# A change to a kernel

A Trainium2 kernel in Tile for eight cores. Each change is traced through the code before it is run; then its result is given, and at the end why.

## The inputs

From the reference program:

~~~python
D_MODEL = 2048
BATCH = 1
SEQ = 256
DEPTH = 1
HEAD_DIM = 128
ATTN_Q_HEADS = 16
ATTN_KV_HEADS = 4
ATTN_GROUP = ATTN_Q_HEADS // ATTN_KV_HEADS
IDX_HEADS = 16
IDX_DIM = 64
TOPK_MAX = 256
Q_BLOCK = 128
RET_HEADS = 8
RET_QK_DIM = 128
RET_V_DIM = 256
RET_CHUNK = 128
ROPE_BASE = 10000.0
D_FF = 4 * D_MODEL
EPS = 1e-6
ATTN_W = ATTN_Q_HEADS * HEAD_DIM
KV_W = ATTN_KV_HEADS * HEAD_DIM
IDX_Q_W = IDX_HEADS * IDX_DIM
RET_QK_W = RET_HEADS * RET_QK_DIM
RET_V_W = RET_HEADS * RET_V_DIM
IN_SPLITS = (ATTN_W, KV_W, KV_W, IDX_Q_W, IDX_DIM, IDX_HEADS,
             RET_QK_W, RET_QK_W, RET_V_W, RET_V_W, D_MODEL, D_MODEL)
D_IN = ATTN_W + 2 * KV_W + IDX_Q_W + IDX_DIM + IDX_HEADS + 2 * RET_QK_W + 2 * RET_V_W + 2 * D_MODEL
kernel_name = "hybrid_dsa_retention_gated_block"
_drawn_inputs = setup_float32
def setup_float32(seed: int = 0) -> dict:
    key = jax.random.key(0)
    ks = jax.random.split(key, 14)
    def w(k, shape, fan_in):
        return jax.random.normal(k, shape, jnp.float32) * fan_in ** -0.5
    def gain(k, shape):
        return 1.0 + 0.02 * jax.random.normal(k, shape, jnp.float32)
    return {
        "x": jax.random.normal(ks[0], (BATCH, SEQ, D_MODEL), jnp.float32),
        "ln1_g": gain(ks[1], (DEPTH, D_MODEL)),
        "w_in": w(ks[2], (DEPTH, D_MODEL, D_IN), D_MODEL),
        "q_norm_g": gain(ks[3], (DEPTH, HEAD_DIM)),
        "k_norm_g": gain(ks[4], (DEPTH, HEAD_DIM)),
        "ret_gn_g": gain(ks[5], (DEPTH, RET_V_W)),
        "ret_gn_b": 0.02 * jax.random.normal(ks[6], (DEPTH, RET_V_W), jnp.float32),
        "w_up_attn": w(ks[7], (DEPTH, ATTN_W, D_MODEL), ATTN_W),
        "w_up_ret": w(ks[8], (DEPTH, RET_V_W, D_MODEL), RET_V_W),
        "w_out": w(ks[9], (DEPTH, D_MODEL, D_MODEL), D_MODEL),
        "ln2_g": gain(ks[10], (DEPTH, D_MODEL)),
        "w_ff1": w(ks[11], (DEPTH, D_MODEL, D_FF), D_MODEL),
        "w_ff2": w(ks[12], (DEPTH, D_FF, D_MODEL), D_FF),
    }
def setup_float32(seed=0):
    import zlib
    import numpy as np
    out = dict(_drawn_inputs(seed))
    spreads = {}
    factors = {'ln1_g': 2.672,
     'q_norm_g': 8.0,
     'k_norm_g': 8.0,
     'ret_gn_g': 8.0,
     'ret_gn_b': 8.0,
     'ln2_g': 9.87}
    for name, (base, spread) in spreads.items():
        noise = np.random.default_rng([zlib.crc32(name.encode()), seed]).standard_normal(out[name].shape)
        drawn = base * np.exp(spread * noise) if base else spread * noise
        out[name] = __import__('jax').numpy.asarray(drawn.astype(out[name].dtype))
    for name, factor in factors.items():
        out[name] = (out[name] * factor).astype(out[name].dtype)
    return out
def setup_inputs():
    return {k: jnp.asarray(v).astype(jnp.bfloat16) for k, v in setup_float32(0).items()}
~~~

## The kernel

This version passes the check below. Lines that stand in the diff are not repeated here, as marked.

~~~python
import numpy as np
from concourse import bass, mybir
BF = mybir.dt.bfloat16
F32 = mybir.dt.float32
ACTF = mybir.ActivationFunctionType
ALU = mybir.AluOpType
AX = mybir.AxisListType
G8 = [list(range(8))]
D = 2048
EPS = 1e-6
NEG = -1e30
O_AQ, O_AK, O_AV, O_IQ, O_IK, O_IW = 0, 2048, 2560, 3072, 4096, 4160
O_RQ, O_RK, O_RV, O_RG, O_GA, O_GB = 4176, 5200, 6224, 8272, 10320, 12368
SCALE = 128 ** -0.5
def input_shard_spec():
    return {}
def _tables():
    pos = np.arange(256, dtype=np.float64)
    inv = 10000.0 ** (-np.arange(0, 128, 2, dtype=np.float64) / 128)
    ang = pos[:, None] * inv[None]
    cs = np.stack([np.cos(ang), np.sin(ang)], 1)
    rot = np.zeros((8, 256, 2, 2, 64), np.float32)
    for h in range(8):
        lg = np.log(1.0 - 2.0 ** (-5.0 - h))
        gq = np.exp(lg * pos)
        gk = np.exp(-lg * pos) * SCALE
        rot[h, :, :, 0] = cs * gq[:, None, None]
        rot[h, :, :, 1] = cs * gk[:, None, None]
    s = np.arange(128)
    tri = (s[None, :] >= s[:, None]).astype(np.float32)
    con = np.concatenate([np.eye(128, dtype=np.float32), tri, np.ones((128, 128), np.float32), tri], 1)
    ca = np.zeros((8, 32, 256), np.float32)
    for c in range(8):
        for t in range(2):
            for i in range(16):
                ca[c, t * 16 + i] = np.where(np.arange(256) <= t * 128 + 16 * c + i, 0.0, NEG)
    return rot, con, ca
def kernel(tc, ins, outs):
    nc = tc.nc
    V, S, P, T, Y = nc.vector, nc.scalar, nc.gpsimd, nc.tensor, nc.sync
    rot_np, con_np, ca_np = _tables()
    rot_d = nc.inline_tensor(rot_np, name="rot_tab")
    con_d = nc.inline_tensor(con_np, name="con_tab")
    ca_d = nc.inline_tensor(ca_np, name="ca_tab")
    pid = nc.partition_id()
    c256 = pid * 256
# ... lines 47 to 52 stand in the diff
    w_o = ins["w_out"][0].rearrange("(k p) n -> p k n", p=128)
    w_1 = ins["w_ff1"][0].rearrange("(k p) n -> p k n", p=128)
# ... lines 55 to 70 stand in the diff
        e_a = ap.tile([128, 8, 2, 256], BF, name="e_a")
# ... lines 72 to 140 stand in the diff
                for t in range(2):
                    T.transpose(ptx[:, k4, t * 128:(t + 1) * 128], xt[:, t, k * 128:(k + 1) * 128], idb[:])
            for k4 in range(4):
# ... lines 144 to 180 stand in the diff
        for t in range(2):
            T.transpose(pti[:, t * 128:(t + 1) * 128], iqk[:, t, 0:128], idf)
# ... lines 183 to 188 stand in the diff
                pl = pa.tile([128, 512], F32, name="pl", tag="pa")
                T.matmul(pl[:, 0:n], iqT[h * 64:(h + 1) * 64, t * 128:(t + 1) * 128], ikT[h * 64:(h + 1) * 64, 0:n], start=True, stop=True)
                if h == 0:
                    ts(sc[:, t, 0:n], pl[:, 0:n], 0.0, iwt[:, t, 0:1], ALU.max, ALU.mult)
                else:
# ... lines 194 to 212 stand in the diff
            xin = psr[t][:, 0:256].rearrange("p (q h d) -> p q h d", q=2, h=2)
            t1 = wk.tile([128, 2, 2, 64], F32, name="rt1", tag="f256", bufs=6)
            t2 = wk.tile([128, 2, 2, 64], F32, name="rt2", tag="f256", bufs=6)
            for h in range(2):
                V.scalar_tensor_tensor(t1[:, :, h], xin[:, :, h], r[:, t:t + 1], rot[:, t, 0], ALU.mult, ALU.mult)
                V.scalar_tensor_tensor(t2[:, :, h], xin[:, :, h], r[:, t:t + 1], rot[:, t, 1], ALU.mult, ALU.mult)
# ... lines 219 to 273 stand in the diff
        T.matmul(py[:, 1], inn[:, 256:384], rv[:, 1], start=False, stop=True)
        orb = cp.tile([128, 2, 256], BF, name="orb")
        for t in range(2):
            st = wk.tile([128, 6], F32, name="st", tag="st")
            V.bn_stats(st[:], py[:, t])
            mv = wk.tile([128, 2], F32, name="mv", tag="mv")
            V.bn_aggr(mv[:], st[:])
            rsd = wk.tile([128, 1], F32, name="rsd", tag="rsd")
            ts(mv[:, 1:2], mv[:, 1:2], EPS, 0.0, ALU.add, ALU.add)
            P.tensor_tensor(rsd[:], mv[:, 1:2], mh[:, 0:1], ALU.pow)
            yn = wk.tile([128, 256], F32, name="yn", tag="f256", bufs=6)
# ... lines 285 to 290 stand in the diff
                T.transpose(pto[:, f, t * 128:(t + 1) * 128], orb[:, t, f * 128:(f + 1) * 128], idb[:])
        orT = cp.tile([128, 2, 256], BF, name="orT")
        V.tensor_copy(orT[:], pto[:])
        send(e_r[:], orT[:], repeat="R p f t -> S p R f t")
        pta = pt.tile([128, 6, 128], BF, name="pta", tag="pt")
        for h in range(3):
            for t in range(2):
# ... lines 298 to 381 stand in the diff
            px = pm.tile([128, 2, 128], F32, name="px", tag="pm")
# ... lines 383 to 394 stand in the diff
                T.matmul(pss2[:, t:t + 1], x2q[:, ct, hs[t]], onesb[:], start=(ct == 0), stop=(ct == 1))
# ... lines 396 to 433 stand in the diff
                T.matmul(pz[:], e_h[t][:, k // 8, k % 8], w2[k // 16][:, k % 16], start=(k == 0), stop=(k == 63))
            ob = cp.tile([128, 256], BF, name=f"ob{t}")
            V.scalar_tensor_tensor(ob[:], pz[:], r2[:, t:t + 1], x2k[:, t], ALU.mult, ALU.add)
            send(e_o[t], ob[:], repeat="R p f -> S p R f")
            Y.dma_start(out_d[t * 128:(t + 1) * 128, :], e_o[t].rearrange("p r f -> p (r f)"))
        cc2_cm.__exit__(None, None, None)
~~~

## The check

Each version is built for the chip and then run in the instruction-level simulator with its race detector on. The run must end, and the outputs must be finite and agree with the reference within bounds. A version can fail by a data race, a semaphore race, a deadlock, NaN or inf, wrong values, a read of memory that it has not written, or a refusal by the build. The simulator fills memory that was never written with NaN and refuses most reads of bytes that still belong to an earlier tile. Tile gives a tile its slot at its first write; tiles of one tag take their slots in the order in which the code first writes them, while other ready work may be reordered; a deadlock over slots is found when the kernel is built. The race detector takes semaphore waits and drains, with what follows from them, as order. Queue order serves between TensorE's matmuls and transposes, except in the row-tile case below; on another engine it does not order a compute instruction's write after an earlier compute instruction's read, whatever the distance. It also counts as data races, when nothing orders them, two engines on one PSUM bank and 32-partition quadrant, reads included; two matmuls from different row tiles of one tiling mode into one bank and quadrant; and two Pool instructions in which different Q7 cores both read or both write the same 16 partitions, the cores being counted from each operand's start partition. A wait on an engine's compute instruction covers its earlier compute instructions. Most reads of SBUF or PSUM bytes last written under another tensor's name are refused, padding included.

## Change 1, to the kernel above

~~~diff
--- before.py
+++ after.py
@@ -47,6 +47,7 @@
     c128 = pid * 128
     kvo = (pid // 2) * 128
     x_d = ins["x"][0]
+    xv = x_d.rearrange("(t p) d -> p t d", p=128)
     w_in = ins["w_in"][0].rearrange("(k p) n -> p k n", p=128)
     w_ua = ins["w_up_attn"][0].rearrange("(k p) n -> p k n", p=128)
     w_ur = ins["w_up_ret"][0].rearrange("(k p) n -> p k n", p=128)
@@ -55,16 +56,26 @@
     w_2 = ins["w_ff2"][0].rearrange("(k p) n -> p k n", p=128)
     out_d = outs[0][0]
     ds = bass.ds
+    SYNC = mybir.DependencyInfo(mybir.DependencyClass.Sync, mybir.DependencyReason.DATA)
+    hist = []
+    def load(out, in_, lag=3, slow=False):
+        i = Y.dma_start(out, in_, allow_slow_non_contiguous=slow)
+        if len(hist) >= lag:
+            tc.add_manual_dep(i.ins, hist[-lag].ins.name, SYNC, reason="bounded loads in flight")
+        hist.append(i)
     def ts(out, in0, s1, s2, op0, op1):
         return V.tensor_scalar(out, in0, s1, s2, op0, op1)
+    def mul(out, in0, s1):
+        return V.tensor_scalar(out, in0, s1, 0.0, ALU.mult, ALU.add)
     with (
         tc.sbuf_pool(name="cst", bufs=1) as cp,
         tc.sbuf_pool(name="agb", bufs=1) as ap,
         tc.sbuf_pool(name="wk", bufs=2) as wk,
-        tc.sbuf_pool(name="w2", bufs=1) as wp2,
+        tc.sbuf_pool(name="wgt", bufs=1) as wp,
         tc.psum_pool(name="pm", bufs=4) as pm,
         tc.psum_pool(name="pt", bufs=2) as pt,
         tc.psum_pool(name="pa", bufs=2) as pa,
+        tc.manual_schedule(engines={mybir.EngineType.PE, mybir.EngineType.SP}),
     ):
         e_b = ap.tile([128, 2, 256], BF, name="e_b")
         e_r = ap.tile([128, 8, 2, 256], BF, name="e_r", tag="e_ro")
@@ -72,69 +83,88 @@
         e_m = [ap.tile([128, 8, 2, 128], BF, name=f"e_m{h}") for h in range(2)]
         e_x = [ap.tile([128, 8, 2, 128], BF, name=f"e_x{h}") for h in range(2)]
         e_s = ap.tile([128, 8, 2], F32, name="e_s")
-        rs_o = ap.tile([16, 2, 256], F32, name="rs_o")
+        rs_o = ap.tile([32, 256], F32, name="rs_o")
         sc = ap.tile([128, 2, 256], F32, name="sc")
-        lp = wp2
-        xt = lp.tile([128, 2, D], BF, name="xt", tag="sE")
-        xv = x_d.rearrange("(t p) d -> p t d", p=128)
-        con = cp.tile([128, 512], F32, name="con")
-        g1t = cp.tile([128, 16], BF, name="g1t")
-        for j in range(2):
-            Y.dma_start(xt[:, :, j * 1024:(j + 1) * 1024], xv[:, :, j * 1024:(j + 1) * 1024])
-        S.dma_start(con[:], con_d[:])
-        S.dma_start(g1t[:], ins["ln1_g"][0].rearrange("(k p) -> p k", p=128), allow_slow_non_contiguous=True)
-        wi = lp.tile([128, 16, 194], BF, name="wi")
-        Y.dma_start(wi[:, :, 0:128], w_in[:, :, ds(O_IQ + c128, 128)])
-        Y.dma_start(wi[:, :, 128:192], w_in[:, :, O_IK:O_IK + 64])
-        Y.dma_start(wi[:, :, 192:194], w_in[:, :, ds(O_IW + pid * 2, 2)], allow_slow_non_contiguous=True)
-        wr = lp.tile([128, 16, 512], BF, name="wr", tag="sA")
-        Y.dma_start(wr[:, :, 0:128], w_in[:, :, ds(O_RQ + c128, 128)])
-        Y.dma_start(wr[:, :, 128:256], w_in[:, :, ds(O_RK + c128, 128)])
-        Y.dma_start(wr[:, :, 256:512], w_in[:, :, ds(O_RV + c256, 256)])
-        rot = cp.tile([128, 2, 2, 2, 64], F32, name="rot", tag="c4")
-        for t in range(2):
-            S.dma_start(rot[:, t], rot_d[ds(pid, 1), t * 128:(t + 1) * 128].rearrange("o p a b d -> p (o a) b d"))
-        wa = lp.tile([128, 16, 512], BF, name="wa", tag="sB")
-        Y.dma_start(wa[:, :, 0:256], w_in[:, :, ds(O_AQ + c256, 256)])
-        Y.dma_start(wa[:, :, 256:384], w_in[:, :, ds(O_AK + kvo, 128)])
-        Y.dma_start(wa[:, :, 384:512], w_in[:, :, ds(O_AV + kvo, 128)])
-        wg = lp.tile([128, 16, 256], BF, name="wg", tag="sD")
-        Y.dma_start(wg[:], w_in[:, :, ds(O_RG + c256, 256)])
-        qkg = cp.tile([128, 2, 128], BF, name="qkg")
-        S.dma_start(qkg[:, 0], ins["q_norm_g"][0].partition_broadcast(128))
-        S.dma_start(qkg[:, 1], ins["k_norm_g"][0].partition_broadcast(128))
-        gn = cp.tile([128, 2, 256], BF, name="gn")
-        S.dma_start(gn[:, 0], ins["ret_gn_g"][0][ds(c256, 256)].partition_broadcast(128))
-        S.dma_start(gn[:, 1], ins["ret_gn_b"][0][ds(c256, 256)].partition_broadcast(128))
-        wab = lp.tile([128, 16, 2, 256], BF, name="wab", tag="sC")
-        Y.dma_start(wab[:, :, 0], w_in[:, :, ds(O_GA + c256, 256)])
-        Y.dma_start(wab[:, :, 1], w_in[:, :, ds(O_GB + c256, 256)])
-        xo = cp.tile([128, 2, 256], BF, name="xo", tag="c1a")
-        S.dma_start(xo[:], x_d[:, ds(c256, 256)].rearrange("(t p) d -> p t d", p=128))
-        g2t = cp.tile([128, 2], BF, name="g2t")
-        S.dma_start(g2t[:], ins["ln2_g"][0][ds(c256, 256)].rearrange("(k p) -> p k", p=128), allow_slow_non_contiguous=True)
-        wur = wp2.tile([128, 16, 256], BF, name="wur", tag="sU")
-        Y.dma_start(wur[:], w_ur[:, :, ds(c256, 256)])
-        wua = wp2.tile([128, 16, 256], BF, name="wua", tag="sV")
-        Y.dma_start(wua[:], w_ua[:, :, ds(c256, 256)])
-        wo = wp2.tile([128, 16, 256], BF, name="wo")
-        Y.dma_start(wo[:], w_o[:, :, ds(c256, 256)])
-        idf = con[:, 0:128]
-        m3 = con[:, 128:512]
+        cc_cm = tc.collective(
+            replica_groups=G8,
+            shared_outs=[rs_o[:], e_b[:], e_r[:], e_a[:], e_m[0][:], e_m[1][:], e_x[0][:], e_x[1][:], e_s[:]],
+            shared_ins=[sc[:]], sems=12)
+        cc = cc_cm.__enter__()
+        sem_i = [0]
+        def send(dst, src, **kw):
+            sm_ = cc.sems[sem_i[0]]
+            sem_i[0] += 1
+            n = cc.remote_dma_broadcast_einops(dst, src, remote_sem=sm_, **kw)
+            cc.wait_inc(sm_, n, acquire=[dst], acquire_for_writing=[src] if "reduce" in kw else [])
         idb = cp.tile([128, 128], BF, name="idb")
-        V.tensor_copy(idb[:], idf)
+        P.memset(idb[:], 0.0)
+        P.affine_select(out=idb[:], in_=idb[:], compare_op=ALU.not_equal, fill=1.0, base=0, pattern=[[-1, 128]], channel_multiplier=1)
         ones = cp.tile([128, 128], F32, name="ones")
         V.memset(ones[:], 1.0)
         onesb = cp.tile([128, 1], BF, name="onesb")
         V.memset(onesb[:], 1.0)
         mh = cp.tile([128, 3], F32, name="mh")
         V.memset(mh[:], -0.5)
+        g1r = cp.tile([16, 128], BF, name="g1r")
+        S.dma_start(g1r[:], ins["ln1_g"][0].rearrange("(k p) -> k p", p=128))
+        xt = wp.tile([128, 2, D], BF, name="xt", tag="sE")
+        wg = wp.tile([128, 16, 256], BF, name="wg", tag="sD")
+        for j in range(4):
+            load(xt[:, :, j * 512:(j + 1) * 512], xv[:, :, j * 512:(j + 1) * 512], lag=6)
+            load(wg[:, j * 4:(j + 1) * 4], w_in[:, j * 4:(j + 1) * 4, ds(O_RG + c256, 256)], lag=6)
+        wi = wp.tile([128, 16, 194], BF, name="wi")
+        load(wi[:, :, 192:194], w_in[:, :, ds(O_IW + pid * 2, 2)], slow=True, lag=5)
+        for j in range(2):
+            ks = slice(j * 8, j * 8 + 8)
+            load(wi[:, ks, 0:128], w_in[:, ks, ds(O_IQ + c128, 128)], lag=4)
+            load(wi[:, ks, 128:192], w_in[:, ks, O_IK:O_IK + 64], lag=4)
+        con = cp.tile([128, 512], F32, name="con")
+        load(con[:], con_d[:])
+        wr = wp.tile([128, 16, 512], BF, name="wr", tag="sA")
+        rot = cp.tile([128, 2, 2, 2, 64], F32, name="rot", tag="c4")
+        for j in range(2):
+            ks = slice(j * 8, j * 8 + 8)
+            load(wr[:, ks, 0:128], w_in[:, ks, ds(O_RQ + c128, 128)])
+            load(wr[:, ks, 128:256], w_in[:, ks, ds(O_RK + c128, 128)])
+            load(wr[:, ks, 256:512], w_in[:, ks, ds(O_RV + c256, 256)])
+            load(rot[:, j], rot_d[ds(pid, 1), j * 128:(j + 1) * 128].rearrange("o p a b d -> p (o a) b d"))
+        ca = cp.tile([32, 256], F32, name="ca")
+        load(ca[:], ca_d[ds(pid, 1)].rearrange("o p s -> (o p) s"))
+        wa = wp.tile([128, 16, 512], BF, name="wa", tag="sB")
+        qkg = cp.tile([128, 2, 128], BF, name="qkg")
+        gn = cp.tile([128, 2, 256], BF, name="gn")
+        for j in range(2):
+            ks = slice(j * 8, j * 8 + 8)
+            load(wa[:, ks, 0:256], w_in[:, ks, ds(O_AQ + c256, 256)])
+            load(wa[:, ks, 256:384], w_in[:, ks, ds(O_AK + kvo, 128)])
+            load(wa[:, ks, 384:512], w_in[:, ks, ds(O_AV + kvo, 128)])
+            load(qkg[:, j], ins["q_norm_g" if j == 0 else "k_norm_g"][0].partition_broadcast(128))
+            load(gn[:, j], ins["ret_gn_g" if j == 0 else "ret_gn_b"][0][ds(c256, 256)].partition_broadcast(128))
+        wab = wp.tile([128, 16, 2, 256], BF, name="wab", tag="sC")
+        for g, o in enumerate((O_GA, O_GB)):
+            for j in range(2):
+                ks = slice(j * 8, j * 8 + 8)
+                load(wab[:, ks, g], w_in[:, ks, ds(o + c256, 256)])
+        xo = cp.tile([128, 2, 256], BF, name="xo", tag="c1a")
+        load(xo[:], x_d[:, ds(c256, 256)].rearrange("(t p) d -> p t d", p=128))
+        g2t = cp.tile([128, 2], BF, name="g2t")
+        load(g2t[:], ins["ln2_g"][0][ds(c256, 256)].rearrange("(k p) -> p k", p=128), slow=True)
+        wur = wp.tile([128, 16, 256], BF, name="wur", tag="sU")
+        wua = wp.tile([128, 16, 256], BF, name="wua", tag="sV")
+        wo = wp.tile([128, 16, 256], BF, name="wo")
+        for w, d in ((wur, w_ur), (wua, w_ua), (wo, w_o)):
+            for j in range(2):
+                ks = slice(j * 8, j * 8 + 8)
+                load(w[:, ks], d[:, ks, ds(c256, 256)])
         g1f = cp.tile([128, 16], F32, name="g1f")
-        V.tensor_copy(g1f[:], g1t[:])
         V.memset(sc[:], 0.0)
-        hhl = lp.tile([128, 2, 16, 256], BF, name="hhl", tag="sH")
+        V.memset(rs_o[:], 0.0)
+        hhl = wp.tile([128, 2, 16, 256], BF, name="hhl", tag="sH")
         hh, hl = hhl[:, 0], hhl[:, 1]
-        for kq in range(4):
+        ptg = pa.tile([128, 16], BF, name="ptg", tag="pa")
+        T.transpose(ptg[:], g1r[:], idb[0:16, 0:16])
+        V.tensor_copy(g1f[:], ptg[:])
+        def trans_x(kq):
             ptx = pt.tile([128, 4, 256], BF, name="ptx", tag="pt")
             for k4 in range(4):
                 k = kq * 4 + k4
@@ -144,37 +174,65 @@
                 k = kq * 4 + k4
                 S.activation(hh[:, k], ptx[:, k4], ACTF.Copy, scale=g1f[:, k:k + 1])
                 V.scalar_tensor_tensor(hl[:, k], ptx[:, k4], g1f[:, k:k + 1], hh[:, k], ALU.mult, ALU.subtract)
+        class Proj:
+            def __init__(self, w, n, lo=False):
+                self.ps = [pm.tile([128, 512], F32, name="ps", tag="pm") for _ in range(2)]
+                self.w, self.n = w, n
+                self.todo = []
+                if lo:
+                    for j in range(2):
+                        self.todo += [(hh, k) for k in range(j * 8, j * 8 + 8)] + [(hl, k) for k in range(j * 8, j * 8 + 8)]
+                else:
+                    self.todo = [(hh, k) for k in range(16)]
+                self.i = 0
+            def run(self, cnt):
+                for _ in range(cnt):
+                    src, k = self.todo[self.i]
+                    for t in range(2):
+                        T.matmul(self.ps[t][:, 0:self.n], src[:, k, t * 128:(t + 1) * 128], self.w[:, k, 0:self.n],
+                                 start=(self.i == 0), stop=(self.i == len(self.todo) - 1))
+                    self.i += 1
+        g3 = Proj(wg, 256)
+        trans_x(0)
+        trans_x(1)
+        g3.run(4)
+        trans_x(2)
+        g3.run(4)
+        trans_x(3)
+        g3.run(8)
         ms = cp.tile([128, 2], F32, name="ms")
         for t in range(2):
-            junk = wk.tile([128, D], mybir.dt.bfloat16, name="junk", tag="junk", bufs=1)
+            junk = wk.tile([128, D], BF, name="junk", tag="junk", bufs=1)
             S.activation(junk[:], xt[:, t], ACTF.Square, scale=float(D) ** -0.5, accum_out=ms[:, t:t + 1])
         r = cp.tile([128, 2], F32, name="r")
         ts(ms[:], ms[:], EPS, 0.0, ALU.add, ALU.add)
         P.tensor_tensor(r[:], ms[:], mh[:, 0:2], ALU.pow)
         rh = cp.tile([128, 2], F32, name="rh")
-        ts(rh[:], r[:], 0.5, 0.0, ALU.mult, ALU.add)
+        mul(rh[:], r[:], 0.5)
         rr = cp.tile([128, 2], F32, name="rr")
         V.tensor_tensor(rr[:], r[:], r[:], ALU.mult)
-        def proj(w, n, lo=False):
-            res = []
-            for t in range(2):
-                ps = pm.tile([128, 512], F32, name="ps", tag="pm")
-                res.append(ps)
-            nn = 32 if lo else 16
-            for i in range(nn):
-                k = i % 16
-                src = hh if i < 16 else hl
-                for t in range(2):
-                    T.matmul(res[t][:, 0:n], src[:, k, t * 128:(t + 1) * 128], w[:, k, 0:n], start=(i == 0), stop=(i == nn - 1))
-            return res
-        psi = proj(wi, 194, lo=True)
+        idf = con[:, 0:128]
+        m3 = con[:, 128:512]
+        g1 = Proj(wi, 194, lo=True)
+        g1.run(32)
+        psi = g1.ps
         iqk = cp.tile([128, 2, 256], F32, name="iqk", tag="c2a")
         iwt = cp.tile([128, 2, 2], F32, name="iwt")
         for t in range(2):
             S.activation(iqk[:, t, 0:128], psi[t][:, 0:128], ACTF.Copy)
-            ts(iqk[:, t, 128:192], psi[t][:, 128:192], r[:, t:t + 1], 0.0, ALU.mult, ALU.add)
-            ts(iqk[:, t, 192:256], psi[t][:, 128:192], r[:, t:t + 1], 0.0, ALU.mult, ALU.add)
+            S.activation(iqk[:, t, 128:192], psi[t][:, 128:192], ACTF.Copy, scale=r[:, t:t + 1])
+            mul(iqk[:, t, 192:256], psi[t][:, 128:192], r[:, t:t + 1])
             V.tensor_copy(iwt[:, t], psi[t][:, 192:194])
+        psg = g3.ps
+        sg = cp.tile([128, 2, 256], F32, name="sg", tag="c2d")
+        for t in range(2):
+            u = wk.tile([128, 256], F32, name="u", tag="f256", bufs=6)
+            v_ = wk.tile([128, 256], F32, name="v_", tag="f256", bufs=6)
+            S.activation(u[:], psg[t][:, 0:256], ACTF.Tanh, scale=rh[:, t:t + 1])
+            S.activation(v_[:], psg[t][:, 0:256], ACTF.Copy, scale=rh[:, t:t + 1])
+            V.scalar_tensor_tensor(sg[:, t], u[:], 1.0, v_[:], ALU.add, ALU.mult)
+        g2 = Proj(wr, 512)
+        g2.run(4)
         iqT = cp.tile([128, 256], F32, name="iqT", tag="c1b")
         ikT = cp.tile([128, 256], F32, name="ikT")
         pti = pt.tile([128, 512], F32, name="pti", tag="pt")
@@ -183,6 +241,7 @@
             T.transpose(pti[:, 256 + t * 128:256 + (t + 1) * 128], iqk[:, t, 128:256], idf)
         S.activation(iqT[:], pti[:, 0:256], ACTF.Copy)
         V.tensor_copy(ikT[:], pti[:, 256:512])
+        g2.run(2)
         for t in range(2):
             n = 128 * (t + 1)
             for h in range(2):
@@ -194,19 +253,10 @@
                     tmp = wk.tile([128, 256], F32, name="stmp", tag="f256", bufs=6)
                     ts(tmp[:, 0:n], pl[:, 0:n], 0.0, iwt[:, t, 1:2], ALU.max, ALU.mult)
                     V.tensor_tensor(sc[:, t, 0:n], sc[:, t, 0:n], tmp[:, 0:n], ALU.add)
-        cc_cm = tc.collective(
-            replica_groups=G8,
-            shared_outs=[rs_o[:], e_b[:], e_r[:], e_a[:], e_m[0][:], e_m[1][:], e_x[0][:], e_x[1][:], e_s[:]],
-            shared_ins=[sc[:]], sems=11)
-        cc = cc_cm.__enter__()
-        sem_i = [0]
-        def send(dst, src, **kw):
-            s = cc.sems[sem_i[0]]
-            sem_i[0] += 1
-            n = cc.remote_dma_broadcast_einops(dst, src, remote_sem=s, **kw)
-            cc.wait_inc(s, n, acquire=[dst], acquire_for_writing=[src] if "reduce" in kw else [])
-        send(rs_o[:], sc[:], reduce="R (S i) t f -> S i t f", op=ALU.add)
-        psr = proj(wr, 512)
+        send(rs_o[0:16, 0:128], sc[:, 0, 0:128], reduce="R (S i) f -> S i f", op=ALU.add)
+        send(rs_o[16:32, :], sc[:, 1], reduce="R (S i) f -> S i f", op=ALU.add)
+        g2.run(10)
+        psr = g2.ps
         rqk = cp.tile([128, 2, 2, 2, 64], BF, name="rqk")
         rv = cp.tile([128, 2, 256], BF, name="rv")
         for t in range(2):
@@ -219,55 +269,40 @@
             V.tensor_tensor(rqk[:, t, :, 0], t1[:, :, 0], t2[:, :, 1], ALU.subtract)
             V.tensor_tensor(rqk[:, t, :, 1], t1[:, :, 1], t2[:, :, 0], ALU.add)
             S.activation(rv[:, t], psr[t][:, 256:512], ACTF.Copy, scale=r[:, t:t + 1])
-        work = cp.tile([16, 2, 256], F32, name="work", tag="c2c")
-        bsel = cp.tile([16, 2, 256], BF, name="bsel")
-        for t in range(2):
-            n = 128 * (t + 1)
-            cat = wk.tile([16, 256], F32, name=f"cat{t}", tag="cat", bufs=2)
-            S.dma_start(cat[:], ca_d[ds(pid, 1), t * 16:(t + 1) * 16].rearrange("o p s -> (o p) s"))
-            V.tensor_tensor(work[:, t], rs_o[:, t], cat[:], ALU.add)
-            m8 = cp.tile([16, 8], F32, name=f"m8_{t}")
-            for _ in range(8):
-                V.max(m8[:], work[:, t, 0:n])
-                V.match_replace(work[:, t, 0:n], m8[:], work[:, t, 0:n], -3e38)
-            bt = wk.tile([16, 256], F32, name=f"bt{t}", tag="f256", bufs=6)
-            ts(bt[:], work[:, t], -2e38, NEG, ALU.is_gt, ALU.mult)
-            V.tensor_tensor(bsel[:, t], bt[:], cat[:], ALU.add)
-        send(e_b[:], bsel[:], repeat="R i t f -> S (R i) t f")
-        psa = proj(wa, 512)
-        aqk = cp.tile([128, 2, 3, 128], BF, name="aqk")
-        av = cp.tile([128, 2, 128], BF, name="av")
-        for t in range(2):
-            sq = wk.tile([128, 3, 128], F32, name="sq", tag="sq")
-            S.activation(sq[:], psa[t][:, 0:384].rearrange("p (h d) -> p h d", h=3), ACTF.Square, scale=128 ** -0.5)
-            s3 = wk.tile([128, 3], F32, name="s3", tag="s3")
-            V.reduce_sum(s3[:], sq[:], axis=AX.X)
-            rn = wk.tile([128, 3], F32, name="rn", tag="rn")
-            ts(rn[:], s3[:], rr[:, t:t + 1], EPS, ALU.mult, ALU.add)
-            P.tensor_tensor(rn[:], rn[:], mh[:], ALU.pow)
-            ts(rn[:], rn[:], r[:, t:t + 1], 0.0, ALU.mult, ALU.add)
-            for h in range(3):
-                V.scalar_tensor_tensor(aqk[:, t, h], psa[t][:, h * 128:(h + 1) * 128], rn[:, h:h + 1], qkg[:, h // 2], ALU.mult, ALU.mult)
-            S.activation(av[:, t], psa[t][:, 384:512], ACTF.Copy, scale=r[:, t:t + 1])
+        work = cp.tile([32, 256], F32, name="work", tag="c1c")
+        bsel = cp.tile([32, 256], BF, name="bsel")
+        V.tensor_tensor(work[:], rs_o[:], ca[:], ALU.add)
+        m8 = cp.tile([32, 8], F32, name="m8")
+        for _ in range(8):
+            V.max(m8[:], work[:])
+            V.match_replace(work[:], m8[:], work[:], -3e38)
+        bt = wk.tile([32, 256], F32, name="bt", tag="f256", bufs=6)
+        ts(bt[:], work[:], -2e38, NEG, ALU.is_gt, ALU.mult)
+        V.tensor_tensor(bsel[:], bt[:], ca[:], ALU.add)
+        send(e_b[:], bsel[:], repeat="R (t i) f -> S (R i) t f", sizes={"t": 2})
+        g4 = Proj(wa, 512)
+        g4.run(4)
         ptr = pt.tile([128, 4, 128], BF, name="ptr", tag="pt")
         for q in range(2):
             for t in range(2):
                 T.transpose(ptr[:, q * 2 + t], rqk[:, t, q].rearrange("p h d -> p (h d)"), idb[:])
         rT = cp.tile([128, 2, 256], BF, name="rT")
         S.activation(rT[:], ptr[:].rearrange("p (q t) d -> p q (t d)", q=2), ACTF.Copy)
+        g4.run(2)
+        ptx2 = pt.tile([128, 2, 256], BF, name="ptx2", tag="pt")
+        rbc = cp.tile([128, 256], F32, name="rbc", tag="c1b")
+        prb = pa.tile([128, 512], F32, name="prb", tag="pa")
+        for t in range(2):
+            dg = wk.tile([128, 128], F32, name="dg", tag="dg")
+            mul(dg[:], idf, rh[:, t:t + 1])
+            T.matmul(prb[:, t * 128:(t + 1) * 128], ones[:], dg[:], start=True, stop=True)
+        V.tensor_copy(rbc[:], prb[:, 0:256])
         pin = pa.tile([128, 512], F32, name="pin", tag="pa")
         T.matmul(pin[:, 0:256], rT[:, 1, 0:128], rT[:, 0, 0:256], start=True, stop=True)
         T.matmul(pin[:, 256:384], rT[:, 1, 128:256], rT[:, 0, 128:256], start=True, stop=True)
         inn = cp.tile([128, 384], BF, name="inn")
         V.tensor_tensor(inn[:], pin[:, 0:384], m3, ALU.mult)
-        psg = proj(wg, 256)
-        sg = cp.tile([128, 2, 256], F32, name="sg", tag="c2d")
-        for t in range(2):
-            u = wk.tile([128, 256], F32, name="u", tag="f256", bufs=6)
-            v_ = wk.tile([128, 256], F32, name="v_", tag="f256", bufs=6)
-            S.activation(u[:], psg[t][:, 0:256], ACTF.Tanh, scale=rh[:, t:t + 1])
-            S.activation(v_[:], psg[t][:, 0:256], ACTF.Copy, scale=rh[:, t:t + 1])
-            V.scalar_tensor_tensor(sg[:, t], u[:], 1.0, v_[:], ALU.add, ALU.mult)
+        g4.run(4)
         py = pa.tile([128, 2, 256], F32, name="py", tag="pa")
         T.matmul(py[:, 0], inn[:, 0:128], rv[:, 0], start=True, stop=True)
         T.matmul(py[:, 1], inn[:, 128:256], rv[:, 0], start=True, stop=False)
@@ -285,6 +320,31 @@
             V.scalar_tensor_tensor(yn[:], py[:, t], mv[:, 0:1], gn[:, 0], ALU.subtract, ALU.mult)
             V.scalar_tensor_tensor(yn[:], yn[:], rsd[:], gn[:, 1], ALU.mult, ALU.add)
             V.tensor_tensor(orb[:, t], yn[:], sg[:, t], ALU.mult)
+        g4.run(6)
+        psa = g4.ps
+        aqk = cp.tile([128, 2, 3, 128], BF, name="aqk")
+        av = cp.tile([128, 2, 128], BF, name="av")
+        for t in range(2):
+            sq = wk.tile([128, 3, 128], F32, name="sq", tag="sq", bufs=1)
+            S.activation(sq[:], psa[t][:, 0:384].rearrange("p (h d) -> p h d", h=3), ACTF.Square, scale=128 ** -0.5)
+            s3 = wk.tile([128, 3], F32, name="s3", tag="s3")
+            V.reduce_sum(s3[:], sq[:], axis=AX.X)
+            rn = wk.tile([128, 3], F32, name="rn", tag="rn")
+            ts(rn[:], s3[:], rr[:, t:t + 1], EPS, ALU.mult, ALU.add)
+            P.tensor_tensor(rn[:], rn[:], mh[:], ALU.pow)
+            mul(rn[:], rn[:], r[:, t:t + 1])
+            for h in range(3):
+                V.scalar_tensor_tensor(aqk[:, t, h], psa[t][:, h * 128:(h + 1) * 128], rn[:, h:h + 1], qkg[:, h // 2], ALU.mult, ALU.mult)
+            S.activation(av[:, t], psa[t][:, 384:512], ACTF.Copy, scale=r[:, t:t + 1])
+        ug = cp.tile([128, 2, 2, 256], F32, name="ug", tag="c4")
+        def gate(g, ct, pg):
+            for k in range(16):
+                T.matmul(pg[:, ct], wab[:, k, g, ct * 128:(ct + 1) * 128], hh[:, k], start=(k == 0), stop=(k == 15))
+            tg = wk.tile([128, 256], F32, name="tg", tag="f256", bufs=6)
+            V.tensor_tensor(tg[:], pg[:, ct], rbc[:], ALU.mult)
+            S.activation(ug[:, g, ct], tg[:], ACTF.Tanh)
+        pg0 = pm.tile([128, 2, 256], F32, name="pg", tag="pm")
+        gate(0, 0, pg0)
         pto = pt.tile([128, 2, 256], BF, name="pto", tag="pt")
         for f in range(2):
             for t in range(2):
@@ -298,84 +358,82 @@
                 T.transpose(pta[:, h * 2 + t], aqk[:, t, h], idb[:])
         aT = cp.tile([128, 3, 256], BF, name="aT")
         S.activation(aT[:], pta[:].rearrange("p (h t) d -> p h (t d)", h=3), ACTF.Copy)
+        gate(0, 1, pg0)
         pr = cp.tile([128, 2, 2, 256], BF, name="pr", tag="c2b")
-        for t in range(2):
+        def score(t, h):
             n = 128 * (t + 1)
-            for h in range(2):
-                pss = pa.tile([128, 512], F32, name="pss", tag="pa")
-                T.matmul(pss[:, 0:n], aT[:, h, t * 128:(t + 1) * 128], aT[:, 2, 0:n], start=True, stop=True)
-                sm = wk.tile([128, 256], F32, name="sm", tag="f256", bufs=6)
-                V.tensor_tensor(sm[:, 0:n], pss[:, 0:n], e_b[:, t, 0:n], ALU.add)
-                mx = wk.tile([128, 1], F32, name="mx", tag="mx")
-                V.reduce_max(mx[:], sm[:, 0:n], axis=AX.X)
-                nm = wk.tile([128, 1], F32, name="nm", tag="nm")
-                ts(nm[:], mx[:], -SCALE, 0.0, ALU.mult, ALU.add)
-                ls = wk.tile([128, 1], F32, name="ls", tag="ls")
-                pe = wk.tile([128, 256], F32, name="pe", tag="f256", bufs=6)
-                S.activation(pe[:, 0:n], sm[:, 0:n], ACTF.Exp, bias=nm[:], scale=SCALE, accum_out=ls[:])
-                rl = wk.tile([128, 1], F32, name="rl", tag="rl")
-                V.reciprocal(rl[:], ls[:])
-                ts(pr[:, h, t, 0:n], pe[:, 0:n], rl[:], 0.0, ALU.mult, ALU.add)
+            pss = pa.tile([128, 512], F32, name="pss", tag="pa")
+            T.matmul(pss[:, 0:n], aT[:, h, t * 128:(t + 1) * 128], aT[:, 2, 0:n], start=True, stop=True)
+            sm = wk.tile([128, 256], F32, name="sm", tag="f256", bufs=6)
+            V.tensor_tensor(sm[:, 0:n], pss[:, 0:n], e_b[:, t, 0:n], ALU.add)
+            mx = wk.tile([128, 1], F32, name="mx", tag="mx")
+            V.reduce_max(mx[:], sm[:, 0:n], axis=AX.X)
+            nm = wk.tile([128, 1], F32, name="nm", tag="nm")
+            mul(nm[:], mx[:], -SCALE)
+            ls = wk.tile([128, 1], F32, name="ls", tag="ls")
+            pe = wk.tile([128, 256], F32, name="pe", tag="f256", bufs=6)
+            S.activation(pe[:, 0:n], sm[:, 0:n], ACTF.Exp, bias=nm[:], scale=SCALE, accum_out=ls[:])
+            rl = wk.tile([128, 1], F32, name="rl", tag="rl")
+            V.reciprocal(rl[:], ls[:])
+            mul(pr[:, h, t, 0:n], pe[:, 0:n], rl[:])
+        pg1 = pm.tile([128, 2, 256], F32, name="pg", tag="pm")
+        for h in range(2):
+            for t in range(2):
+                score(t, h)
+        gate(1, 0, pg1)
         pTt = cp.tile([128, 2, 3, 128], BF, name="pTt")
         po = pa.tile([128, 2, 256], F32, name="po", tag="pa")
         oaT = cp.tile([128, 2, 256], BF, name="oaT")
-        for h in range(2):
+        def ptrans(h):
             ptp = pt.tile([128, 3, 128], BF, name="ptp", tag="pt")
             T.transpose(ptp[:, 0], pr[:, h, 0, 0:128], idb[:])
             T.transpose(ptp[:, 1], pr[:, h, 1, 0:128], idb[:])
             T.transpose(ptp[:, 2], pr[:, h, 1, 128:256], idb[:])
             S.activation(pTt[:, h], ptp[:], ACTF.Copy)
+        ptrans(0)
+        gate(1, 1, pg1)
+        ptrans(1)
+        for f in range(2):
+            for t in range(2):
+                T.transpose(ptx2[:, f, t * 128:(t + 1) * 128], xo[:, t, f * 128:(f + 1) * 128], idb[:])
+        for h in range(2):
             T.matmul(po[:, h, 0:128], av[:, 0], pTt[:, h, 0], start=True, stop=True)
             T.matmul(po[:, h, 128:256], av[:, 0], pTt[:, h, 1], start=True, stop=False)
             T.matmul(po[:, h, 128:256], av[:, 1], pTt[:, h, 2], start=False, stop=True)
         V.tensor_copy(oaT[:], po[:])
         send(e_a[:], oaT[:], repeat="R p f t -> S p R f t")
-        rbc = cp.tile([128, 256], F32, name="rbc", tag="c1b")
-        prb = pa.tile([128, 512], F32, name="prb", tag="pa")
-        for t in range(2):
-            dg = wk.tile([128, 128], F32, name="dg", tag="dg")
-            ts(dg[:], idf, rh[:, t:t + 1], 0.0, ALU.mult, ALU.add)
-            T.matmul(prb[:, t * 128:(t + 1) * 128], ones[:], dg[:], start=True, stop=True)
-        V.tensor_copy(rbc[:], prb[:, 0:256])
-        ug = cp.tile([128, 2, 2, 256], F32, name="ug", tag="c4")
-        for g in range(2):
-            pg = pm.tile([128, 2, 256], F32, name="pg", tag="pm")
-            for ct in range(2):
-                for k in range(16):
-                    T.matmul(pg[:, ct], wab[:, k, g, ct * 128:(ct + 1) * 128], hh[:, k], start=(k == 0), stop=(k == 15))
-                tg = wk.tile([128, 256], F32, name="tg", tag="f256", bufs=6)
-                V.tensor_tensor(tg[:], pg[:, ct], rbc[:], ALU.mult)
-                S.activation(ug[:, g, ct], tg[:], ACTF.Tanh)
-        ptx2 = pt.tile([128, 2, 256], BF, name="ptx2", tag="pt")
-        for f in range(2):
-            for t in range(2):
-                T.transpose(ptx2[:, f, t * 128:(t + 1) * 128], xo[:, t, f * 128:(f + 1) * 128], idb[:])
         xoT = cp.tile([128, 2, 256], F32, name="xoT")
         V.tensor_copy(xoT[:], ptx2[:])
         g2f = cp.tile([128, 2], F32, name="g2f")
         V.tensor_copy(g2f[:], g2t[:])
-        w1 = [wp2.tile([128, 16, 512], BF, name=f"w1_{j}", tag="s" + "AB"[j]) for j in range(2)]
+        g2h = cp.tile([128, 2], F32, name="g2h")
+        mul(g2h[:], g2f[:], 0.5)
+        xgT = cp.tile([128, 2, 256], F32, name="xgT")
+        for ct in range(2):
+            mul(xgT[:, ct], xoT[:, ct], g2f[:, ct:ct + 1])
+        w1 = [wp.tile([128, 16, 512], BF, name=f"w1_{j}", tag="s" + "AB"[j]) for j in range(2)]
         for j in range(2):
-            for q in range(2):
-                Y.dma_start(w1[j][:, q * 8:(q + 1) * 8], w_1[:, q * 8:(q + 1) * 8, ds(pid * 1024 + j * 512, 512)])
-        w2 = []
+            for q in range(4):
+                ks = slice(q * 4, q * 4 + 4)
+                load(w1[j][:, ks], w_1[:, ks, ds(pid * 1024 + j * 512, 512)])
         mT = [cp.tile([128, 2, 128], BF, name=f"mT{h}") for h in range(2)]
         hs = [slice(0, 128), slice(128, 256)]
+        pus = [pm.tile([128, 2, 2, 128], F32, name="pu", tag="pm") for _ in range(2)]
+        m1s = [wk.tile([128, 2, 128], F32, name="m1", tag="m1") for _ in range(2)]
+        def up(s, h):
+            w, e = ((wur, e_r), (wua, e_a))[s]
+            for ct in range(2):
+                for k in range(16):
+                    T.matmul(pus[h][:, s, ct], w[:, k, ct * 128:(ct + 1) * 128], e[:, k // 2, k % 2, hs[h]], start=(k == 0), stop=(k == 15))
         for h in range(2):
-            pu = pm.tile([128, 2, 2, 128], F32, name="pu", tag="pm")
-            for s, (w, e) in enumerate(((wur, e_r), (wua, e_a))):
-                for ct in range(2):
-                    for k in range(16):
-                        T.matmul(pu[:, s, ct], w[:, k, ct * 128:(ct + 1) * 128], e[:, k // 2, k % 2, hs[h]], start=(k == 0), stop=(k == 15))
-            m1 = wk.tile([128, 2, 128], F32, name="m1", tag="f256", bufs=6)
+            up(0, h)
+            V.scalar_tensor_tensor(m1s[h][:], ug[:, 1, :, hs[h]], 1.0, pus[h][:, 0], ALU.add, ALU.mult)
+        for h in range(2):
+            up(1, h)
             m2 = wk.tile([128, 2, 128], F32, name="m2", tag="f256", bufs=6)
-            V.scalar_tensor_tensor(m1[:], ug[:, 1, :, hs[h]], 1.0, pu[:, 0], ALU.add, ALU.mult)
-            V.scalar_tensor_tensor(m2[:], ug[:, 0, :, hs[h]], 1.0, pu[:, 1], ALU.add, ALU.mult)
-            V.tensor_tensor(mT[h][:], m1[:], m2[:], ALU.add)
+            V.scalar_tensor_tensor(m2[:], ug[:, 0, :, hs[h]], 1.0, pus[h][:, 1], ALU.add, ALU.mult)
+            V.tensor_tensor(mT[h][:], m1s[h][:], m2[:], ALU.add)
             send(e_m[h][:], mT[h][:], repeat="R p f t -> S p R f t")
-        for j in range(4):
-            w2.append(wp2.tile([128, 16, 256], BF, name=f"w2_{j}", tag="s" + "DEUV"[j]))
-            Y.dma_start(w2[j][:], w_2[:, j * 16:(j + 1) * 16, ds(c256, 256)])
         x2T = cp.tile([128, 2, 256], F32, name="x2T", tag="c2a")
         x2g = [cp.tile([128, 2, 128], BF, name=f"x2g{h}") for h in range(2)]
         for h in range(2):
@@ -383,12 +441,30 @@
             for ct in range(2):
                 for k in range(16):
                     T.matmul(px[:, ct], wo[:, k, ct * 128:(ct + 1) * 128], e_m[h][:, k // 2, k % 2], start=(k == 0), stop=(k == 15))
+                V.scalar_tensor_tensor(x2g[h][:, ct], px[:, ct], g2h[:, ct:ct + 1], xgT[:, ct, hs[h]], ALU.mult, ALU.add)
+            send(e_x[h][:], x2g[h][:], repeat="R p f t -> S p R f t")
             V.scalar_tensor_tensor(x2T[:, :, hs[h]], px[:], 0.5, xoT[:, :, hs[h]], ALU.mult, ALU.add)
-            for ct in range(2):
-                S.activation(x2g[h][:, ct], x2T[:, ct, hs[h]], ACTF.Copy, scale=g2f[:, ct:ct + 1])
-            send(e_x[h][:], x2g[h][:], repeat="R p f t -> S p R f t")
+        w2 = []
+        for j in range(4):
+            w2.append(wp.tile([128, 16, 256], BF, name=f"w2_{j}", tag="s" + "DEUV"[j]))
+            for q in range(2):
+                ks = slice(q * 8, q * 8 + 8)
+                load(w2[j][:, ks], w_2[:, j * 16 + q * 8:j * 16 + q * 8 + 8, ds(c256, 256)])
         x2q = cp.tile([128, 2, 256], BF, name="x2q", tag="c1a")
         S.activation(x2q[:], x2T[:], ACTF.Square, scale=float(D) ** -0.5)
+        e_h = [wp.tile([128, 8, 8, 128], BF, name=f"e_h{h}", tag="s" + "HC"[h]) for h in range(2)]
+        e_oo = ap.tile([128, 2, 8, 256], BF, name="e_oo", tag="e_ro")
+        e_o = [e_oo[:, 0], e_oo[:, 1]]
+        hT = [cp.tile([128, 8, 128], BF, name=f"hT{h}", tag="c2" + "ed"[h]) for h in range(2)]
+        def ff1(h, j):
+            pf = pm.tile([128, 4, 128], F32, name="pf", tag="pm")
+            for ct in range(4):
+                for k in range(16):
+                    T.matmul(pf[:, ct], w1[j][:, k, ct * 128:(ct + 1) * 128], e_x[h][:, k // 2, k % 2], start=(k == 0), stop=(k == 15))
+            rl_ = wk.tile([128, 4, 128], F32, name="rl_", tag="rl_")
+            S.activation(rl_[:], pf[:], ACTF.Relu)
+            V.tensor_tensor(hT[h][:, j * 4:(j + 1) * 4], rl_[:], rl_[:], ALU.mult)
+        ff1(0, 0)
         pss2 = pa.tile([128, 512], F32, name="pss2", tag="pa")
         for t in range(2):
             for ct in range(2):
@@ -396,38 +472,26 @@
         ssb = cp.tile([128, 2], F32, name="ssb")
         V.tensor_copy(ssb[:], pss2[:, 0:2])
         send(e_s[:], ssb[:], repeat="R p t -> S p R t")
+        cc_cm.__exit__(None, None, None)
+        cc2_cm = tc.collective(replica_groups=G8, shared_outs=[e_h[0][:], e_h[1][:], e_oo[:]], sems=4)
+        cc = cc2_cm.__enter__()
+        sem_i[0] = 0
         x2k = cp.tile([128, 2, 256], F32, name="x2k", tag="c2b")
         pxk = pt.tile([128, 2, 256], F32, name="pxk", tag="pt")
         for t in range(2):
             for ct in range(2):
                 T.transpose(pxk[:, t, ct * 128:(ct + 1) * 128], x2T[:, ct, hs[t]], idf)
         V.tensor_copy(x2k[:], pxk[:])
+        ff1(0, 1)
+        send(e_h[0][:], hT[0][:], repeat="R p f t -> S p R f t")
         s2 = cp.tile([128, 2], F32, name="s2")
         V.reduce_sum(s2[:], e_s[:].rearrange("p r t -> p t r"), axis=AX.X)
         r2 = cp.tile([128, 2], F32, name="r2")
         ts(s2[:], s2[:], EPS, 0.0, ALU.add, ALU.add)
         V.reciprocal(r2[:], s2[:])
-        e_h = [wp2.tile([128, 8, 8, 128], BF, name=f"e_h{h}", tag="s" + "HC"[h]) for h in range(2)]
-        e_oo = ap.tile([128, 2, 8, 256], BF, name="e_oo", tag="e_ro")
-        e_o = [e_oo[:, 0], e_oo[:, 1]]
-        hT = [cp.tile([128, 8, 128], BF, name=f"hT{h}", tag="c2" + "cd"[h]) for h in range(2)]
-        cc2_cm = None
-        for h in range(2):
-            for j in range(2):
-                pf = pm.tile([128, 4, 128], F32, name="pf", tag="pm")
-                for ct in range(4):
-                    for k in range(16):
-                        T.matmul(pf[:, ct], w1[j][:, k, ct * 128:(ct + 1) * 128], e_x[h][:, k // 2, k % 2], start=(k == 0), stop=(k == 15))
-                rl_ = wk.tile([128, 4, 128], F32, name="rl_", tag="rl_")
-                S.activation(rl_[:], pf[:], ACTF.Relu)
-                V.tensor_tensor(hT[h][:, j * 4:(j + 1) * 4], rl_[:], rl_[:], ALU.mult)
-            if h == 0:
-                cc_o = cc
-                cc_cm.__exit__(None, None, None)
-                cc2_cm = tc.collective(replica_groups=G8, shared_outs=[e_h[0][:], e_h[1][:], e_oo[:]], sems=4)
-                cc = cc2_cm.__enter__()
-                sem_i[0] = 0
-            send(e_h[h][:], hT[h][:], repeat="R p f t -> S p R f t")
+        ff1(1, 0)
+        ff1(1, 1)
+        send(e_h[1][:], hT[1][:], repeat="R p f t -> S p R f t")
         for t in range(2):
             pz = pm.tile([128, 256], F32, name="pz", tag="pm")
             for k in range(64):
~~~

### Trace

1. Inventory, in diff order.
   - Hunk 1: adds `xv`, a DRAM view.
   - Hunk 2: adds `load` (SP DMAs with manual Sync edges) and `mul`; renames the pool to `wgt`; puts PE and SP under `manual_schedule`.
   - Hunk 3: `rs_o` becomes [32,256]. The collective opens at the top with 12 semaphores. `idb` is made on Pool, the gain comes through `g1r` and `ptg`, and loads are split.
   - Hunk 4: `Proj` interleaves groups in `pm`; `g3` runs first.
   - Hunks 5 to 7: pieces of `g2` run between the index scores; the reduction becomes two sends; selection runs once on 32 rows; `prb` moves up.
   - Hunks 8 and 9: `g4` is consumed later; `gate`, `score`, `ptrans` and `up` are reordered; `ptx2`, `xgT`, `g2h`, `m1s` are used.
   - Hunks 10 and 11: `x2g` comes straight from `px`; `w2` loads move; `hT` uses tags c2e and c2d; the second collective opens before `ff1(0, 1)`.

2. Can the load edges form a cycle? `tc.add_manual_dep(i.ins, hist[-lag].ins.name, ...)` makes load i wait for load i-lag, always earlier. With `lag=6` the seventh load waits for the first; later ones use 5, 4 or 3. Every edge points backwards, and SP keeps that order.

3. SP also waits for slots. `w1_0` takes sA from `wr`, last read by `g2.run(10)`; `w1_1` takes sB from `wa`, last read by `g4.run(6)`. `w2` takes sD, sE, sU, sV from `wg`, `xt`, `wur`, `wua`. The last two are read by `up`, whose operands were loaded before. No wanted release depends on a later SP load.

4. `pm` has 4 banks. First writes are g3 (2), g1 (2), g2 (2, after `sg` reads g3), g4 (2, after `iqk` and `iwt` read g1), pg0 and pg1 (after `rqk` and `rv` read g2), then two `pus` (after `aqk` and `av` read g4). Next come px, px, pf and the rest. PE order puts the matmuls feeding each release earlier. At `g2.run(4)`, `psg` needs only `rh`, from `ms` and `xt`. No cycle.

5. `pt` has two banks. `ptx2` is named beside `prb` but first written after `ptrans(1)`; a slot comes at first write, so it does not block `pto`, `pta` or `ptp`. In `pa`, ptg, four pl, prb, pin, py, four pss, po and pss2 each have a reader independent of a later PE instruction. The total stays 4+2+2=8 banks.

6. Does interleaving clear another group's bits? The Trainium skill's PSUM page says `first_mm` clears the bank and quadrants its output touches. g2 and g4 interleave with other tiles in other banks. In `pus[h]`, region 0's groups are finished before `up(1, h)` starts region 1; cleared bits leave data in place. The Vector read of `pus[h][:, 0]` shares a bank with PE, which Tile orders. The same holds for `px[:, ct]` read between the two ct groups.

7. New operands. `T.transpose(ptg[:], g1r[:], idb[0:16, 0:16])` turns bf16 [16,128] into bf16 [128,16]: 16 elements, even, unit step, legal by the PSUM page's pair rule. `idb` is written by `memset` then `affine_select` over the same partitions; both are tracked by Tile. `g1f` is written before `trans_x` reads it. Pool touches no PSUM.

8. `g1` with `lo=True`: the first trip is (hh,0), trip 8 is (hl,0), trip 16 is (hh,8), the last is (hl,15). That is 32 pairs, matching `g1.run(32)`. g2: 4+2+10=16. g4: 4+2+4+6=16. g3: 4+4+8=16; `g3.run(4)` after two `trans_x` uses k up to 3, with 8 available. Stops are reached.

9. Semaphores: first collective 2 (rs_o), e_b, e_r, e_a, 2 e_m, 2 e_x, e_s = 10 of 12. The second has 2 e_h and 2 e_o = 4 of 4. `sem_i[0] = 0` accompanies the new `cc`.

10. `rs_o` coverage: rows 0:16 receive columns 0:128, rows 16:32 all 256. The gap [0:16, 128:256] is read by `V.tensor_tensor(work[:], rs_o[:], ca[:], ALU.add)`; `V.memset(rs_o[:], 0.0)` wrote it. `ca` there is -1e30. In short rows eight `max` rounds may replace such entries; `bsel` then gets 0 + ca = -1e30, and unreplaced ones -2e30. Both mask. `m8` over 256 columns selects the same valid scores.

11. Can a peer touch `sc` or `rs_o` before these writes? `cc_cm.__enter__()` now precedes both memsets and the score computation, while `shared_ins=[sc[:]]`. Were readiness signalled at entry for good, a peer's reduction could meet the local writes. If it is signalled where `send` is traced, the accesses to `sc` and `rs_o` precede it and order it. The printed lines do not show which; the Trainium skill does not say. `acquire_for_writing=[src]` after the wait fits a hand-over at the send, but also one at entry. This stays open.

12. `send(e_b[:], bsel[:], repeat="R (t i) f -> S (R i) t f", sizes={"t": 2})` has partitions (t i), t stepping 16 rows. The DMA page warns that a non-leading dim stepping whole partitions mis-addresses. Row t*16+i of `bsel` must land at partition R*16+i, block t. Whether the helper splits t into separate DMAs is not shown; the explicit size suggests the split is known to it. Also open.

13. Values: `x2g` = px·0.5·g2 + xo·g2, equal to g2·(0.5·px+xo). `x2T` is written after both reads of `px`. `e_s` is read after `cc_cm.__exit__`, but its `wait_inc` acquired it; the old code read `e_x[1]` after exit likewise.

14. Tag reuse: rbc takes c1b after `iqT`'s score matmuls; `ug` takes c4 after `rot`; `hT[1]` takes c2d after `sg`; x2q takes c1a after `ptx2` has read `xo`. e_h takes sH and sC, whose last readers are in `gate(1, 1)`, before the second collective opens. e_oo takes e_r's slot, last read by `up(0, 1)`.

15. Space: added are xgT 2 KiB, c2e 2, m1 2, ca 1, c1c 1, small ones under 1; dropped are c2c 2, cat 2, rs_o 1, bsel 0.5, one sq 1.5, and others. Growth is about 1 KiB, so the sum is skipped.

16. Weighing: slots, banks, counts, tags and arithmetic close. The riskiest new accesses are the writes to `sc` and `rs_o` inside the collective, closed only if `send`, which follows them in the code, carries the hand-over; if not, a data race comes first. Next is the partition-splitting `e_b` send. No printed line makes either a certain failure. The forecast is a pass, with moderate confidence.

Verdict before the run: it passes the check (chance of passing: 62 in 100).

### Result

The version failed with a data race.

~~~text
concourse.bass_interp.WorkerRaceCondition: Worker process crashed during simulation: 1 (exit code 1), 2 (exit code 1), 4 (exit code 1), 5 (exit code 1), 6 (exit code 1), 7 (exit code 1), 8 (exit code 1)
Worker 1 raised bass_rust.RaceCondition: Multi-core race on sc_133: prior op issued by core 0, current op issued by core 2 (detected on core 0)
READ(sc_133) without proper synchronization with prior op WRITE(sc_133) which is core 0 DVE instruction #4, but this READ is only synchronized with core 0 DVE instructions through #0.
Prior Instruction I-212 : DVE Memset wait:S[DMAHOSTGEN0_88]>=16 out=[dt.float32@sc_133_set:[[512, 128], [1, 512]]] mode=Const constant=0  layer=timed_kernel
Current Instruction I-458 :  PL RemoteDMABroadcastHostgenTriggerAnt wait:S[monotonic_255]>=R[Pool_monotonic_255_cnt] out=[dt.float32@rs_o_132_set:[[256, 16], [1, 128]]] in=[dt.float32@sc_133_set:[[512, 128], [1, 128]]] contiguous_bytes=512 remote_sem=101 remote_sem_name=collective_0_88 local_sem_update=SyncUpdate(sync_type='semaphore', id=126, ant_name='DMAHOSTGEN1_88', update_mode='sem-add-imm', update_value=16, update_reg=None) src_stride_d=4194304 src_stride_i=262144 src_stride_j=0 dst_stride_s=0 dst_stride_i=262144 dst_stride_j=0 dim_i=16 dim_j=1 dst_shared=False cce=1 cce_dtype=10 replica [cut]
Prior Instruction Traceback:
File "kernel.py", line 160, in kernel
V.memset(sc[:], 0.0)
Current Instruction Traceback:
File "kernel.py", line 256, in kernel
send(rs_o[0:16, 0:128], sc[:, 0, 0:128], reduce="R (S i) f -> S i f", op=ALU.add)
File "kernel.py", line 97, in send
n = cc.remote_dma_broadcast_einops(dst, src, remote_sem=sm_, **kw)
~~~

## Trying a fix

Step 11 found this. In worker 1's message, cut near its end, core 2's I-458 (line 256) reads core 0's `sc` unordered with DVE memset #4 (line 160). A repair must tell every peer that `sc`, scores included, is finished, and hold both pulls until all say so.

~~~diff
--- before.py
+++ after.py
@@ -86,15 +86,16 @@
         rs_o = ap.tile([32, 256], F32, name="rs_o")
         sc = ap.tile([128, 2, 256], F32, name="sc")
+        e_f = ap.tile([128, 8, 2], F32, name="e_f")
         cc_cm = tc.collective(
             replica_groups=G8,
-            shared_outs=[rs_o[:], e_b[:], e_r[:], e_a[:], e_m[0][:], e_m[1][:], e_x[0][:], e_x[1][:], e_s[:]],
+            shared_outs=[rs_o[:], e_b[:], e_r[:], e_a[:], e_m[0][:], e_m[1][:], e_x[0][:], e_x[1][:], e_s[:], e_f[:]],
             shared_ins=[sc[:]], sems=12)
         cc = cc_cm.__enter__()
         sem_i = [0]
-        def send(dst, src, **kw):
+        def send(dst, src, hold=False, **kw):
             sm_ = cc.sems[sem_i[0]]
             sem_i[0] += 1
             n = cc.remote_dma_broadcast_einops(dst, src, remote_sem=sm_, **kw)
-            cc.wait_inc(sm_, n, acquire=[dst], acquire_for_writing=[src] if "reduce" in kw else [])
+            cc.wait_inc(sm_, n, acquire=[dst], acquire_for_writing=[src] if "reduce" in kw else [], block_collective=hold)
         idb = cp.tile([128, 128], BF, name="idb")
         P.memset(idb[:], 0.0)
@@ -254,4 +255,7 @@
                     ts(tmp[:, 0:n], pl[:, 0:n], 0.0, iwt[:, t, 1:2], ALU.max, ALU.mult)
                     V.tensor_tensor(sc[:, t, 0:n], sc[:, t, 0:n], tmp[:, 0:n], ALU.add)
+        scf = cp.tile([128, 2], F32, name="scf")
+        V.reduce_sum(scf[:], sc[:], axis=AX.X)
+        send(e_f[:], scf[:], hold=True, repeat="R p t -> S p R t")
         send(rs_o[0:16, 0:128], sc[:, 0, 0:128], reduce="R (S i) f -> S i f", op=ALU.add)
         send(rs_o[16:32, :], sc[:, 1], reduce="R (S i) f -> S i f", op=ALU.add)
~~~

The new Vector sum reads all of `sc`, so its push follows the memset and every score. Each core's Pool wait, set by `block_collective`, counts the pushes of all eight cores before either pull starts. The push copies the form of the `e_s` send; eleven of twelve semaphores are used, and the two added tiles are tiny. No waiting cycle appears, since each push precedes its wait. The `e_b` partition split stays unproven and could fail next; a pass is still likelier than not. Chance of passing: 66 in 100.

The patched version passed the check.

The run confirms that this handshake orders every peer's pull after the owner's writes of `sc`, and that the `e_b` send passes; nothing was run on a chip. The patch cures the fault and keeps the opening early. It costs a semaphore, an extra exchange, and Pool's freedom to run past its wait. Opening the collective after the last score write, as the kernel before the change did, is another place to mend.

## Why change 1 failed

A broadcast with `reduce=` is a pull (settled from the tools' source): each core reads its slice from all eight cores' `sc`, so every source must be ready on its owner before any peer reads it. Before the change the collective was entered after the score loop, and entry offered a finished `sc`. The change moved the entry ahead of those writes, and no later line told the peers about them.

On a chip the effect was not run, and no printed line shows a peer getting stale bytes.

The trace in hindsight. Step 11 reached the right place, "Can a peer touch `sc` or `rs_o` before these writes?", and even named the failing outcome, but left it open, and step 16 turned an open risk into a forecast of a pass. Besides picking a semaphore, the printed `send` of the failing version does two things: the broadcast, and `wait_inc` with `acquire=[dst]` and, for a reduction, `acquire_for_writing=[src]`. By default that call executes nothing; this core's later accesses to `dst` and its later writes of `src` wait for the count. It tells peers nothing about earlier writes of `sc`, so it was no evidence for a hand-over at the send, which step 11 said it fits as well as one at entry. The line offering `sc` to peers is `shared_ins=[sc[:]]` in `tc.collective`, and the diff moved it from after the score loop to before `V.memset(sc[:], 0.0)`. With no other hand-over after the scores, that move should have decided the verdict. Steps 11 and 16 also set `rs_o` beside `sc`, but only a core's own pull writes its `rs_o`, so that memset needs no hand-over to peers.

Step 1 has pieces of `g2` run between the index scores; the code runs them before and after the score loop, which did not decide the run. Step 9's counts hold for the failing version. Step 12's `e_b` send stands unchanged in the patched version, so that suspicion was unfounded for this check.

To carry over. When a change moves the opening of a collective, or a write of a buffer in its `shared_ins`, check that every local write whose values a `reduce=` send is to pull still comes before the opening, or that a later exchange tells the peers of those writes before they pull; the later `wait_inc` on the pull itself does not order them for peers.
